# A change to a kernel

A Trainium2 kernel in raw Bass. Each change is traced through the code before it is run; then its result is given, and at the end why.

## The inputs

From the reference program:

~~~python
D_MODEL = 1024
BATCH = 1
SEQ = 512
DEPTH = 2
DEC_BATCH = 8
DEC_SEQ = 1
PAST_LEN = 4096
PAGE_SIZE = 128
F32 = jnp.float32
EPS = 1e-6
N_EVEN = (DEPTH + 1) // 2
N_ODD = DEPTH // 2
H_RET = 4
DK_RET = D_MODEL // 8
DV_RET = 2 * DK_RET
RET_CHUNK = 128
H_DIFF = 4
DH_DIFF = D_MODEL // 16
DV_DIFF = 2 * DH_DIFF
Q_BLOCK = 128
ROPE_THETA = 10000.0
RET_QK = H_RET * DK_RET
RET_V = H_RET * DV_RET
DIFF_QK = H_DIFF * 2 * DH_DIFF
DIFF_V = H_DIFF * DV_DIFF
EVEN_IN = 2 * RET_QK + 2 * RET_V + 2 * DIFF_QK + DIFF_V
EVEN_MIX = RET_V + DIFF_V
EVEN_SPLITS = (RET_QK, 2 * RET_QK, 2 * RET_QK + RET_V, 2 * RET_QK + 2 * RET_V,
               2 * RET_QK + 2 * RET_V + DIFF_QK, 2 * RET_QK + 2 * RET_V + 2 * DIFF_QK)
GMLP_E = 3 * D_MODEL
GMLP_GROUPS = 8
GMLP_CHUNK = 128
D_FF = 4 * D_MODEL
kernel_name = "hybrid_retention_diffattn_gmlp_decode_step"
~~~

The reference program's inputs, by name, type and shape:

~~~text
x_prompt: float32 [1, 512, 1024]
x_sample: float32 [8, 1, 1024]
state_ret: float32 [1, 8, 4, 128, 256]
cache_k: float32 [1, 320, 128, 4, 128]
cache_v: float32 [1, 320, 128, 4, 128]
page_table: int32 [8, 32]
rms_mix_g: float32 [2, 1024]
rms_ffn_g: float32 [2, 1024]
w_ffn_up: float32 [2, 1024, 4096]
w_ffn_down: float32 [2, 4096, 1024]
w_in_even: float32 [1, 1024, 4608]
w_out_even: float32 [1, 1536, 1024]
q_norm_g: float32 [1, 64]
k_norm_g: float32 [1, 64]
lam_q1: float32 [1, 64]
lam_k1: float32 [1, 64]
lam_q2: float32 [1, 64]
lam_k2: float32 [1, 64]
subln_g: float32 [1, 128]
w_in_odd: float32 [1, 1024, 6144]
ln_v_g: float32 [1, 3072]
ln_v_b: float32 [1, 3072]
w_s: float32 [1, 8, 128, 128]
b_s: float32 [1, 8, 128]
w_out_odd: float32 [1, 3072, 1024]
~~~

## The kernel

This version passes the check below. Parts that the changes do not touch are left out, as marked.

~~~python
import math
from contextlib import ExitStack
import concourse.bass as bass
import numpy as np
from concourse import mybir
DT = mybir.dt
F32, F32R, I32 = DT.float32, DT.float32r, DT.int32
ACT = mybir.ActivationFunctionType
ALU = mybir.AluOpType
AXX = mybir.AxisListType.X
P = 128
D = 1024
SEQ = 512
NS = 8
T = SEQ + NS
HALF = T // 2
KD = D // P
NT = SEQ // P
D_FF, E_G = 4096, 3072
PAST, PAGE = 4096, 128
NPAGES = PAST // PAGE
EPS = 1e-6
H = 4
DKR, DVR = 128, 256
DH = 64
# ... lines 26 to 28 left out
KC, CW = 4, 256
AHEAD = 3
N_IN, N_V = 18, 12
IN_COLS = ([3072 + CW * i for i in range(6)] + [CW * i for i in range(4)]
           + [c + CW * h for h in range(H) for c in (1024, 2048)])
PHASES = {}
def _phases():
    at = 0
# ... lines 37 to 40 left out
        PHASES[name] = (at, groups, macros)
# ... lines 42 to 46 left out
MID = ["up00", "up01", "u0", "u1", "up10", "up11"]
MID0 = {n: 2 * sum(PHASES[m][2] for m in MID[:i]) for i, n in enumerate(MID)}
GP = 2
# ... lines 50 to 56 stand in the diff
def kv_step(j):
    out = []
    if j < NG:
# ... lines 60 to 67 stand in the diff
        out.append(("soft3", j // GPS - 1))
    v = j - LAG
    if v >= 0:
# ... lines 71 to 76 stand in the diff
    for m in ROPED:
# ... lines 78 to 85 stand in the diff
        if 2 <= i < len(UNITS) + 2:
            after[at].append(("dB", i - 2))
# ... lines 88 to 93 left out
    for h in range(H):
        line = [(11 + 2 * h, t) for t in range(NT + 1)] + [(12 + 2 * h, 0)]
        for i, at in enumerate(line):
            if i >= 2:
                after[at].append(("rC", h, i - 2))
            if 1 <= i < NT + 1:
                after[at].append(("rB", h, i - 1))
# ... lines 101 to 111 stand in the diff
    return after
AFTER = plan()
ORDER = [s for m in range(N_IN + 1) for t in range(NT + 1) for s in AFTER[m, t]]
TURN_FILL = {s: i for i, s in enumerate([s for s in ORDER if s[0] in ("turn", "dB")])}
OUT_FILL = {s: i for i, s in enumerate([s for s in ORDER if s[0] in ("qb", "snew", "dB", "rB", "pvT")])}
def constants():
    f = np.float32
    i = np.arange(P)
    ident = np.eye(P, dtype=f)
    causal = np.greater_equal(i[None, :], i[:, None]).astype(f)
# ... lines 122 to 128 stand in the diff
    g = np.array(GAMMA, np.float64)
    xi = np.ones((P, NT + 1, H))
# ... lines 131 to 141 stand in the diff
def wait(eng, sem, value):
    if isinstance(value, int) and value <= 0:
        return
    eng.wait_ge(sem, value)
def repeat(eng, n, body, first=0, last=0):
    first = min(first, n)
# ... lines 148 to 163 left out
class Chain:
    def __init__(self, eng, sem):
        self.eng, self.sem, self.n = eng, sem, 0
    def __call__(self, ins):
        self.n += 1
        ins.then_inc(self.sem, 1)
        self.eng.wait_ge(self.sem, self.n)
class Chunk:
    def __init__(self, first, per, i, off):
        self.n = first + off + per * i
        self.slot = (first + off) % 4
        self.landed = 16 * ((first + off) // 2 + 1) + 8 * per * i
# ... lines 176 to 182 stand in the diff
            def __init__(self, start, end=None):
                self.at, self.end = (start + 31) & ~31, end or LIMIT
            def __call__(self, name, shape, dt=F32):
                tile = nc.alloc_sbuf_tensor_at(name, shape, dt, offset=self.at)
                self.at = (self.at + 4 * int(np.prod(shape[1:])) + 31) & ~31
                assert self.at <= self.end + 31, (name, self.at - self.end)
                return tile
        r = Region(nc.sbuf_base)
# ... lines 191 to 197 stand in the diff
        xg_hi = r("xg_hi", [P, KD, T], F32R)
        xg_lo = r("xg_lo", [P, KD, T], F32R)
        ones = r("ones", [P, P])
# ... lines 201 to 209 left out
        sq = r("sq", [P, 2, T])
        sqsum = r("sqsum", [P, T])
# ... lines 212 to 224 stand in the diff
        rkn = r("rkn", [P, NT, 512])
        pq = r("pq", [P, 2, 512])
# ... lines 227 to 230 left out
        dvn = r("dvn", [P, NT, 512])
        over2 = r.at
# ... lines 233 to 244 stand in the diff
        vst = r("vst", [81, P])
        r = Region(over1, over2)
# ... lines 247 to 263 left out
        OTs, pn, zp, vTs, snw = (tiny[:, 64 * i:64 * i + 64] for i in range(5))
        rr = tiny[:, 320:340]
        mxm, nmx, zz, rz, rsd, mv = (tiny[:, 340 + 2 * i:342 + 2 * i] for i in range(6))
        dn4, so4, so4r = tiny[:, 352:356], tiny[0:NS, 356:360], tiny[0:NS, 360:364]
# ... lines 268 to 274 stand in the diff
        tmp2 = r("tmp2", [P, 2, T])
        bst5 = r("bst5", [P, 5, N_V, 6])
# ... lines 277 to 291 left out
        wsr = r("wsr", [P, 8, P])
# ... lines 293 to 298 left out
        ps = ctx.enter_context(nc.psum_tensor("ps", [P, 8, 512], F32))
        NAT, PV, PAIR, TURN, OUT = (0, 1), (2, 3), (4, 5), 6, 7
# ... lines 301 to 304 left out
        def sem(name):
            return ctx.enter_context(nc.semaphore(name))
        const_loaded, x_loaded, vec_loaded, row_loaded, pt_loaded = (
            sem(n) for n in ("const_loaded", "x_loaded", "vec_loaded", "row_loaded", "pt_loaded"))
        raw_loaded = [sem(f"raw_loaded{i}") for i in range(2)]
        hi_made, lo_made, chunk_multiplied = sem("hi_made"), sem("lo_made"), sem("chunk_multiplied")
        xg_hi_made, xg_lo_made = sem("xg_hi_made"), sem("xg_lo_made")
        nat_ready, nat_read, acc_read = sem("nat_ready"), sem("nat_read"), sem("acc_read")
        sq_made, sq_summed = sem("sq_made"), sem("sq_summed")
        stat_ready, root_made, rstd_made = sem("stat_ready"), sem("root_made"), sem("rstd_made")
        mid_made, mid_hi_made, mid_lo_made, gelu_made = (
            sem(n) for n in ("mid_made", "mid_hi_made", "mid_lo_made", "gelu_made"))
        pro_turned, pro_copied, pro_root, pro_set = (sem(n) for n in ("pro_turned", "pro_copied", "pro_root", "pro_set"))
        lam_sums, lam_exps, lam_made = sem("lam_sums"), sem("lam_exps"), sem("lam_made")
        act_chain, dve_chain = sem("act_chain"), sem("dve_chain")
        turn_ready, turn_read, out_ready, out_read, pair_ready = (
            sem(n) for n in ("turn_ready", "turn_read", "out_ready", "out_read", "pair_ready"))
# ... lines 322 to 327 stand in the diff
        row_max, all_max, shifted, exped, o_copied, snew_rows = (
            sem(n) for n in ("row_max", "all_max", "shifted", "exped", "o_copied", "snew_rows"))
        d_max, d_exp, d_mixed, d_sq, d_ss, d_root, d_done = (
            sem(n) for n in ("d_max", "d_exp", "d_mixed", "d_sq", "d_ss", "d_root", "d_done"))
        r_masked, r_state, r_stats, r_root, r_done, ret_stored = (
            sem(n) for n in ("r_masked", "r_state", "r_stats", "r_root", "r_done", "ret_stored"))
        s_zeroed, s_turned, s_placed, k_masked, outer_ready, state_made, s_out = (
            sem(n) for n in ("s_zeroed", "s_turned", "s_placed", "k_masked", "outer_ready", "state_made", "s_out"))
# ... lines 336 to 343 left out
        ein_ready, ein_read, lnrow_used, gate_loaded, lnb_loaded = (
            sem(n) for n in ("ein_ready", "ein_read", "lnrow_used", "gate_loaded", "lnb_loaded"))
        y_turned, y_copied, stored = sem("y_turned"), sem("y_copied"), sem("stored")
        SCALE = float(DH) ** -0.5
# ... lines 348 to 357 left out
        def lo(dve, c):
            if isinstance(c.n, int) and c.n >= CHUNKS:
                return
            dve.wait_ge(hi_made, c.n + 1)
            dve.tensor_tensor(w_lo[:, c.slot], raw[:, c.slot % 2], w_hi[:, c.slot].bitcast(F32),
                              ALU.subtract).then_inc(lo_made, 1)
        def multiplied(name, mac):
            c0, groups, _ = PHASES[name]
# ... lines 366 to 368 left out
        def _(sp):
            sp.dma_start(cst[:, :], consts).then_inc(const_loaded, 16)
            for row, v in ((0, rms_mix_g), (16, rms_ffn_g), (32, ln_v_g), (56, ln_v_b), (80, subln_g)):
                n = int(np.prod(v.shape)) // P
                sp.dma_start(vst[row:row + n, :], v.rearrange("l (k p) -> (l k) p", p=P)).then_inc(vec_loaded, 16)
            sp.dma_start(xss[:, :], xs_dram).then_inc(x_loaded, 16)
            sp.dma_start(xst[:, :, :], x_prompt[0].rearrange("(t p) d -> p t d", p=P)).then_inc(x_loaded, 16)
            def chunk_in(c, w, g, at):
# ... lines 377 to 385 stand in the diff
                    for mm in range(per):
                        for g in range(groups):
                            chunk_in(Chunk(c0, groups * per, i, groups * mm + g), w, g, CW * per * i + CW * mm)
                repeat(sp, macros // per, step, first=1)
            def mlp(layer):
                for h in range(2):
                    stream(f"up{layer}{h}", w_ffn_up[layer][:, 2048 * h:2048 * h + 2048], 2)
                    stream(f"dn{layer}{h}", w_ffn_down[layer][2048 * h:2048 * h + 2048, :], 2)
            stream("oe", w_out_even[0], 4)
            mlp(0)
            stream("v", w_in_odd[0][:, E_G:2 * E_G], 2)
            for h in range(2):
                stream(f"u{h}", w_in_odd[0][:, 1536 * h:1536 * h + 1536], 2)
                stream(f"oo{h}", w_out_odd[0][1536 * h:1536 * h + 1536, :], 4)
            mlp(1)
# ... lines 401 to 408 stand in the diff
                sp.wait_ge(s0_stored[i], 16 * NS // 2)
        @block.gpsimd
        def _(pool):
            pool.memset(ones[:, :], 1.0).then_inc(pro_set, 1)
            pool.dma_start(ptb[:, :], page_table.rearrange("s n -> (s n)").unsqueeze(0)).then_inc(pt_loaded, 16)
            pool.dma_start(sug[:, :], subln_g[0].partition_broadcast(P)).then_inc(row_loaded, 16)
            for i, v in enumerate((q_norm_g, k_norm_g)):
# ... lines 416 to 439 stand in the diff
                if n == 0:
                    wait(pool, stat_ready, e - 1)
                    pool.tensor_copy(sqsum[:, :], sq[:, k % 2, :]).then_inc(sq_summed, 1)
                else:
                    pool.wait_ge(sq_summed, k)
                    pool.tensor_tensor(sqsum[:, :], sqsum[:, :], sq[:, k % 2, :], ALU.add).then_inc(sq_summed, 1)
# ... lines 446 to 479 left out
            for n in range(KD):
                add_square(1, n)
            mlp(0)
            for n in range(KD):
                add_square(2, n)
            pool.dma_start(wsr[:, :, :], w_s[0].rearrange("g t s -> t g s")).then_inc(gate_loaded, 16)
            pool.dma_start(bsB[:, :, :].rearrange("p g t -> p (g t)"),
                           b_s[0].rearrange("g t -> (g t)").partition_broadcast(P)).then_inc(gate_loaded, 16)
            pool.dma_start(w00[:, :], w_s[0][:, 0, 0].partition_broadcast(NS), allow_slow_non_contiguous=True
                           ).then_inc(gate_loaded, 16)
            pool.dma_start(lnrow[:, :], ln_v_g[0].partition_broadcast(NS)).then_inc(gate_loaded, 16)
# ... lines 491 to 498 left out
        def _(act):
# ... lines 500 to 522 left out
            def evacuate(m, t):
# ... lines 524 to 530 left out
                if m in ROPED:
                    i = ROPED.index(m)
# ... lines 533 to 539 stand in the diff
                    dst = dvn[:, t, cols] if t < NT else svs[:, cols]
                else:
                    h, gate = (m - 10) // 2, (m - 10) % 2
                    cols = slice(DVR * h, DVR * h + DVR)
                    if gate:
                        func = ACT.Silu
                        if t < NT:
                            wait(act, r_done, NT * (h - 1) + t + 1)
                        dst = sg[:, t, :] if t < NT else srg[:, cols]
                    else:
# ... lines 550 to 559 left out
                        dst = rv[:, 1 - h % 2, t, :] if t < NT else srv[:, cols]
                act.activation(dst, src, func, scale=rstdN[rows, t:t + 1]).then_inc(nat_read, 1)
            def act_step(step):
                kind, i = step[0], step[1] if len(step) > 1 else None
                if kind == "rope" and i < 4:
# ... lines 565 to 569 left out
                    act.activation(rr, rr, ACT.Sqrt, scale=1.0 / DH, bias=EPS).then_inc(rope_rooted, 1)
                elif kind == "turn":
                    hh = step[2]
                    act.wait_ge(turn_ready, TURN_FILL[step] + 1)
                    dst = {0: qT, 2: kT, 6: rqT, 8: rkT}[i & ~1][:, 2 * (i % 2) + hh, :]
                    act.activation(dst, ps[:, TURN, :], ACT.Copy).then_inc(turn_read, 1)
                    if i in (2, 3) and hh == 1:
# ... lines 577 to 583 stand in the diff
                elif kind == "qb":
                    wait(act, k_scored, GPS * (i - 1))
                    act.wait_ge(out_ready, OUT_FILL[step] + 1)
                    act.activation(Qb[:, i % 2, :], ps[:, OUT, :], ACT.Copy).then_inc(out_read, 1)
                elif kind == "snew":
                    act.wait_ge(out_ready, OUT_FILL[step] + 1)
# ... lines 590 to 601 stand in the diff
                    q = UNITS[i][0]
                    nk = P * (q + 1)
# ... lines 604 to 606 left out
                    for m in range(2):
                        e = act.activation(pq[:, m, 0:nk], ps[:, PAIR[m], 0:nk], ACT.Exp, bias=nmx[:, m:m + 1],
                                           scale=SCALE, accum_out=zz[:, m:m + 1])
# ... lines 610 to 724 left out
            c0, _, macros = PHASES["v"]
            def v_step(i):
                for mm in range(2):
# ... lines 728 to 732 left out
                    for t in range(NT + 1):
# ... lines 734 to 738 left out
                        dst = vn[:, t, span(CW * mac, CW)] if t < NT else vs[:, span(CW * mac, CW)]
                        act.activation(dst, ps[rows, t, 0:CW], ACT.Gelu, scale=rstdN[rows, t:t + 1]).then_inc(nat_read, 1)
# ... lines 741 to 744 left out
            act.wait_ge(R_ready, 1)
            act.activation(RB[:, 0:4, :], ps[:, 7, :].rearrange("p (g t) -> p g t", g=4), ACT.Copy)
# ... lines 747 to 753 stand in the diff
            mlp(1, 3, None)
            for k in range(KD):
# ... lines 756 to 758 left out
            for i in range(2):
                act.wait_ge(y_turned, KD + 1 + i)
                act.activation(yss[:, 512 * i:512 * i + 512], ps[0:NS, 4 + i, :], ACT.Copy).then_inc(y_copied, 1)
        @block.vector
        def _(dve):
# ... lines 764 to 785 left out
            def rope_step(m):
# ... lines 787 to 818 left out
                if not diff:
                    dec = (C["xi"] if m < 8 else C["kd"]).rearrange("p (t h) -> p t h", h=H)[:, :, 2 * (m % 2):2 * (m % 2) + 2]
# ... lines 821 to 826 stand in the diff
                dve.tensor_copy(row[:, cols], x[0:NS, NT, :]).then_inc(roped, 1)
            def dve_step(step):
                kind, i = step[0], step[1] if len(step) > 1 else None
                if kind == "rope":
# ... lines 831 to 865 stand in the diff
                    for m in range(2):
                        last = dve.tensor_reduce(mxm[:, m:m + 1], ps[:, PAIR[m], 0:nk], AXX, ALU.max)
                    chain(last)
                    wait(dve, d_exp, i)
                    dve.tensor_scalar(nmx, mxm, -SCALE, None, ALU.mult).then_inc(d_max, 1)
# ... lines 871 to 896 left out
                    dve.tensor_tensor(scm[:, :], ps[:, PAIR[0], 0:P], C["causal"], ALU.mult).then_inc(r_masked, 1)
# ... lines 898 to 915 left out
                elif kind == "rC":
# ... lines 917 to 920 left out
                    out = ro[:, n, DVR * h:DVR * h + DVR]
                    chain(dve.tensor_scalar(out, onat[:, :], mv[:, 0:1], rsd[:, 1:2], ALU.subtract, ALU.mult))
# ... lines 923 to 935 stand in the diff
            def mask_keys(s):
                wait(dve, outer_ready, s - 1)
                dve.tensor_scalar(kmask[:, s % 2, :], srk, ident[0:NS, s:s + 1], None, ALU.mult).then_inc(k_masked, 1)
# ... lines 939 to 1038 left out
                repeat(dve, macros // 2, step, first=1)
            def mlp(layer, e, following):
                expand(f"up{layer}0", False, e)
# ... lines 1042 to 1047 stand in the diff
            def v_step(i):
                for mm in range(2):
# ... lines 1050 to 1073 left out
            chain(dve.reciprocal(lnr, lnr))
            for t in range(NT):
                dve.tensor_scalar(vn[:, t, :], vn[:, t, :], mvN[:, 2 * t:2 * t + 1], lnr[:, t:t + 1], ALU.subtract, ALU.mult
                                  ).then_inc(v_normed, 1)
            chain(dve.tensor_scalar(vs[:, :], vs[:, :], mvN[0:NS, 8:9], lnr[0:NS, 4:5], ALU.subtract, ALU.mult))
            dve.wait_ge(gate_loaded, 16 * 4)
            dve.tensor_tensor(vs[:, :], vs[:, :], lnrow[:, :], ALU.mult).then_inc(lnrow_used, 1)
            chain(dve.tensor_tensor(dg[:, :, :], ident[0:NS, 0:NS].unsqueeze(1).broadcast_to([NS, 8, NS]),
                                    w00[:, :].unsqueeze(2).broadcast_to([NS, 8, NS]), ALU.mult))
            dve.wait_ge(R_copied, 1)
            def gate_block(c):
# ... lines 1085 to 1106 left out
        def _(pe):
# ... lines 1108 to 1122 left out
            def natural(m_chunks, t, bank):
                tok = slice(P * t, P * t + (P if t < NT else NS))
                out = ps[0:P if t < NT else NS, bank, 0:CW]
                for g in range(2):
                    for k in range(KC):
                        kk, slot = KC * g + k, m_chunks[g].slot
# ... lines 1129 to 1136 left out
            def pe_step(step):
                kind, i = step[0], step[1] if len(step) > 1 else None
# ... lines 1139 to 1146 left out
                elif kind == "qb":
                    pe.wait_ge(roped, 2)
                    wait(pe, out_read, OUT_FILL[step])
                    pe.matmul(ps[:, OUT, :], ident[0:NS, i:i + 1].broadcast_to([NS, P]), sqs, start=True, stop=True
                              ).then_inc(out_ready, 1)
                elif kind == "snew":
                    pe.wait_ge(snew_rows, 1)
                    wait(pe, out_read, OUT_FILL[step])
                    pe.matmul(ps[:, OUT, 0:64], ones[0:NS, :], sexp, start=True, stop=True).then_inc(out_ready, 1)
# ... lines 1156 to 1174 stand in the diff
                    q, h = UNITS[i]
                    nk = P * (q + 1)
                    if i == 0:
                        pe.wait_ge(turn_read, TURN_FILL["turn", 3, 1] + 1)
                    wait(pe, d_exp, i)
                    for m in range(2):
                        rows, out = slice(DH * m, DH * m + DH), ps[:, PAIR[m], 0:nk]
                        pe.matmul(out, qT[rows, h, P * q:P * q + P], kT[rows, h, 0:nk], start=True, stop=False,
                                  skip_group_check=True)
                        last = pe.matmul(ps[:, PAIR[m], nk - P:nk], ident, C["hide"], start=False, stop=True,
                                         skip_group_check=True)
# ... lines 1186 to 1301 left out
            def squares(e):
                pe.wait_ge(sq_summed, KD * e)
                pe.wait_ge(acc_read, BLOCK0[{1: "up00", 2: "u0", 3: "up10"}[e]])
                if e == 2:
                    for t in range(NT + 1):
                        rows = P if t < NT else NS
                        pe.matmul(ps[0:rows, 5, t:t + 1], sqsum[:, P * t:P * t + rows], ones[:, 0:1], start=True, stop=True,
                                  skip_group_check=True)
# ... lines 1310 to 1320 left out
            c0, _, macros = PHASES["v"]
            def v_step(i):
                for mm in range(2):
# ... lines 1324 to 1326 left out
                    for t in range(NT + 1):
                        if isinstance(mac, int) and mac == 0:
                            pe.wait_ge(xg_lo_made, KD * 3)
                            pe.wait_ge(acc_read, BLOCK0["u0"])
                        else:
                            pe.wait_ge(nat_read, 5 * mac + (5 * N_IN - 5 + t + 1))
                        natural(cs, t, t)
                        if isinstance(mac, int) and mac == 0 and t == 1:
                            squares(2)
            repeat(pe, macros // 2, v_step, first=1)
            pe.wait_ge(root_made, 2)
            pe.wait_ge(gate_loaded, 16 * 4)
            for g in range(8):
                last = turn(ps[:, 5 + g // 4, P * (g % 4):P * (g % 4) + P], wsr[:, g, :], P)
            last.then_inc(ws_turned, 1)
            pe.wait_ge(ws_masked, 1)
            pe.wait_ge(nat_read, 5 * (N_IN + N_V))
# ... lines 1344 to 1355 left out
            for c in range(24):
                last = pe.matmul(ps[:, 5, NS * c:NS * c + NS], vs[:, P * c:P * c + P], dg[:, c // 3, :], start=True, stop=True,
                                 skip_group_check=True)
# ... lines 1359 to 1377 left out
_INS = ["x_prompt", "x_sample", "state_ret", "cache_k", "cache_v", "page_table", "rms_mix_g", "rms_ffn_g", "w_ffn_up",
        "w_ffn_down", "w_in_even", "w_out_even", "q_norm_g", "k_norm_g", "lam_q1", "lam_k1", "lam_q2", "lam_k2", "subln_g",
        "w_in_odd", "ln_v_g", "ln_v_b", "w_s", "b_s", "w_out_odd"]
# ... lines 1381 to 1387 stand in the diff
        arrays[f"in_{name}"] = a
# ... lines 1389 to 1394 stand in the diff
~~~

## The check

Each version is built for the chip and then run in the instruction-level simulator with its race detector on. The run must end, and the outputs must be finite and agree with the reference within bounds. A version can fail by a data race, a semaphore race, a deadlock, NaN or inf, wrong values, a read of memory that it has not written, or a refusal by the build. The simulator fills memory that was never written with NaN and refuses most reads of bytes that still belong to an earlier tile.

## Change 1, to the kernel above

~~~diff
--- before.py
+++ after.py
@@ -50,7 +50,7 @@
 GPS = NPAGES // GP
 NG = NS * GPS
 LAG = GPS + 2
-KSLOTS, VSLOTS = 2, 2
+KSLOTS, VSLOTS = 3, 3
 STEPS = NG + LAG
 ROPED = (0, 1, 2, 3, 6, 7, 8, 9)
 UNITS = [(q, h) for q in range(NT) for h in range(H)]
@@ -60,8 +60,8 @@
         out.append(("K", j))
         if (j + 1) % GPS == 0:
             out.append(("soft1", j // GPS))
-            if j // GPS + 2 < NS:
-                out.append(("qb", j // GPS + 2))
+        if j >= GPS and j % GPS == 4 and j // GPS + 1 < NS:
+            out.append(("qb", j // GPS + 1))
     if j >= GPS and j % GPS == 0 and j // GPS <= NS:
         out.append(("soft2", j // GPS - 1))
     if j >= GPS and j % GPS == 1 and j // GPS <= NS:
@@ -71,6 +71,8 @@
         out.append(("V", v))
         if (v + 1) % GPS == 0:
             out.append(("pvT", v // GPS))
+    if 0 <= v + 1 < NG:
+        out.append(("split", v + 1))
     return out
 def plan():
     after = {(m, t): [] for m in range(N_IN + 1) for t in range(NT + 1)}
@@ -78,8 +80,8 @@
         after[m + 1, 0].append(("rope", m))
         after[m + 2, 0].append(("turn", m, 0))
         after[m + 2, 1].append(("turn", m, 1))
-    after[3, 1].append(("qb", 0))
-    after[3, 2].append(("qb", 1))
+    after[2, 3].append(("qb", 0))
+    after[2, 4].append(("qb", 1))
     after[4, 1].append(("snew",))
     slots = [(m, t) for m in range(6, 11) for t in range(NT + 1)]
     for i, at in enumerate(slots):
@@ -101,11 +103,12 @@
             if i < NT:
                 after[at].append(("rA", h, i))
     step = 0
-    for m in range(4, N_IN):
+    for m in range(3, N_IN):
         for t in range(NT + 1):
             for _ in range(2):
-                after[m, t] += kv_step(step)
-                step += 1
+                if step < STEPS:
+                    after[m, t] += kv_step(step)
+                    step += 1
     while step < STEPS:
         after[N_IN, NT] += kv_step(step)
         step += 1
@@ -122,7 +125,7 @@
     hide = np.where(i[None, :] > i[:, None], f(-1e30), f(0)).astype(f)
     pos = np.concatenate([np.arange(SEQ), np.full(P, PAST)]).astype(f)
     def tables(d):
-        inv = (f(1.0) / np.power(f(10000.0), np.arange(0, d, 2, dtype=f) / f(d)).astype(f)).astype(f)
+        inv = (f(1.0) / np.power(10000.0, np.arange(0, d, 2) / d).astype(f)).astype(f)
         ang = (pos[:, None] * inv[None, :]).astype(f)
         return tuple(fn(ang).astype(f).reshape(NT + 1, P, d // 2).transpose(1, 0, 2).reshape(P, -1)
                      for fn in (np.cos, np.sin))
@@ -131,11 +134,12 @@
     kd = np.full((P, NT + 1, H), DKR ** -0.5)
     xi[:, :NT] = (g[None, :] ** (i[:, None] + 1.0))[:, None]
     kd[:, :NT] *= (g[None, :] ** -(i[:, None] + 1.0))[:, None]
-    parts = [ident, causal, hide, *tables(DKR), *tables(DH), xi.reshape(P, -1).astype(f), kd.reshape(P, -1).astype(f)]
+    fold = np.equal(i[:, None] % NS, np.arange(NS)[None, :]).astype(f)
+    parts = [ident, causal, hide, fold, *tables(DKR), *tables(DH), xi.reshape(P, -1).astype(f), kd.reshape(P, -1).astype(f)]
     return np.concatenate(parts, axis=1).astype(f)
 CONST_AT = {}
 NCONST = 0
-for _n, _w in (("ident", P), ("causal", P), ("hide", P), ("cosr", 5 * 64), ("sinr", 5 * 64), ("cosd", 5 * 32),
+for _n, _w in (("ident", P), ("causal", P), ("hide", P), ("fold", NS), ("cosr", 5 * 64), ("sinr", 5 * 64), ("cosd", 5 * 32),
                ("sind", 5 * 32), ("xi", 20), ("kd", 20)):
     CONST_AT[_n] = (NCONST, _w)
     NCONST += _w
@@ -176,7 +180,7 @@
 def build(nc, x_prompt, x_sample, state_ret, cache_k, cache_v, page_table, rms_mix_g, rms_ffn_g, w_ffn_up, w_ffn_down,
           w_in_even, w_out_even, q_norm_g, k_norm_g, lam_q1, lam_k1, lam_q2, lam_k2, subln_g, w_in_odd, ln_v_g,
           ln_v_b, w_s, b_s, w_out_odd, consts,
-          y_prompt, y_sample, ret_prompt, ret_sample, k_prompt, v_prompt, k_sample, v_sample, gv_sample):
+          y_prompt, y_sample, ret_prompt, ret_sample, k_prompt, v_prompt, k_sample, v_sample, gv_sample, x_kept):
     with ExitStack() as ctx:
         LIMIT = nc.sbuf_usable_end
         class Region:
@@ -191,7 +195,9 @@
         cst = r("cst", [P, NCONST])
         C = {n: cst[:, a:a + w] for n, (a, w) in CONST_AT.items()}
         ident = C["ident"]
+        x_at = r.at
         xT = r("xT", [P, KD, T])
+        x_end = r.at
         raw = r("raw", [P, 2, KC, CW])
         w_hi = r("w_hi", [P, 4, KC, CW], F32R)
         w_lo = r("w_lo", [P, 4, KC, CW], F32R)
@@ -212,13 +218,15 @@
         base = r.at
         r = Region(shared, base)
         swp = r("swp", [P, 5, CW])
-        osb = r("osb", [NS, 512])
+        osb = r("osb", [2 * NS, 512])
         gqk = r("gqk", [P, 2, DH])
         sug = r("sug", [P, P])
         r = Region(base)
-        kbuf = r("kbuf", [P, KSLOTS, GP, 512])
-        vbuf = r("vbuf", [P, VSLOTS, GP, 512])
-        Sc = r("Sc", [P, 3, NPAGES + 1, 8])
+        vat = r.at + (KSLOTS - 1) * GP * 2048
+        kbuf = [r(f"kbuf{i}", [P, GP, 512]) for i in range(KSLOTS - 1)]
+        vbuf = [r(f"vbuf{i}", [P, GP, 512]) for i in range(VSLOTS - 1)]
+        Sc = r("Sc", [P, 2, NPAGES + 1, 8])
+        Ps = r("Ps", [P, 2, NPAGES, 2 * NS], F32R)
         Qb = r("Qb", [P, 2, 512])
         rqT = r("rqT", [P, H, SEQ])
         rkT = r("rkT", [P, H, SEQ])
@@ -233,12 +241,21 @@
         stg = r("stg", [P, 3, 5, CW])
         r.at = over2 + 4 * 4096
         end2 = r.at
-        smp = r("smp", [NS, 5, 512])
-        sqs, sks, svs, srq, srk = (smp[:, i, :] for i in range(5))
-        tiny = r("tiny", [P, 560])
+        smp = r("smp", [NS, 4, 512])
+        sqs, sks, svs, srq = (smp[:, i, :] for i in range(4))
+        srk = sks
+        tiny = r("tiny", [P, 490])
         doN = r("doN", [P, NT, 512])
         srg = r("srg", [NS, 1024])
         ptb = r("ptb", [1, NS * NPAGES], I32)
+        r = Region(x_at, x_end)
+        kbuf.append(r(f"kbuf{KSLOTS - 1}", [P, GP, 512]))
+        vbuf.append(r(f"vbuf{VSLOTS - 1}", [P, GP, 512]))
+        v_hi = r("v_hi", [P, 2, GP, 512], F32R)
+        r = Region(vat)
+        v_lo = [r(f"v_lo{i}", [P, GP, 512], F32R) for i in range(VSLOTS - 1)]
+        r = Region(x_at + GP * 2048, x_end)
+        v_lo.append(r(f"v_lo{VSLOTS - 1}", [P, GP, 512], F32R))
         r = Region(over1, over2)
         xst = r("xst", [P, NT, D])
         xss = r("xss", [NS, D])
@@ -268,7 +285,7 @@
         bst, bso, mvo = tiny[:, 364:370], tiny[0:NS, 370:394], tiny[0:NS, 394:402]
         mx8, mxa = tiny[:, 402:410], tiny[:, 410:418]
         snat, sexp = tiny[0:NS, 418:426], tiny[0:NS, 426:490]
-        zi = tiny[:, 490:554]
+        zi = tiny[:, 426:490]
         fo, fq, fr = snw[:, 0:32], snw[:, 32:64], zp[:, 0:32]
         r = Region(base)
         tmp1 = r("tmp1", [P, 2, T])
@@ -322,6 +339,8 @@
         k_loaded = [sem(f"k_loaded{i}") for i in range(KSLOTS)]
         v_loaded = [sem(f"v_loaded{i}") for i in range(VSLOTS)]
         k_scored, v_used = sem("k_scored"), sem("v_used")
+        v_hi_made, v_lo_made, p_hi_made, p_lo_made = (sem(n) for n in ("v_hi_made", "v_lo_made", "p_hi_made", "p_lo_made"))
+        x_saved, x_back = sem("x_saved"), sem("x_back")
         rope_squared, rope_summed, rope_rooted, roped = (
             sem(n) for n in ("rope_squared", "rope_summed", "rope_rooted", "roped"))
         k_stored, v_stored = sem("k_stored"), sem("v_stored")
@@ -377,9 +396,45 @@
                 wait(sp, lo_made, c.n - 1)
                 rows = w.rearrange("(g k p) n -> g p k n", k=KC, p=P)[g]
                 sp.dma_start(raw[:, c.slot % 2], rows[:, :, span(at, CW)]).then_inc(raw_loaded[c.slot % 2], 16)
-            for m, col in enumerate(IN_COLS):
-                for g in range(2):
-                    chunk_in(Chunk(0, 0, 0, 2 * m + g), w_in_even[0], g, col)
+            def page(dst, cache, s, n, done):
+                at = s * NPAGES + n
+                pg = sp.value_load(ptb[0:1, at:at + 1], min_val=0, max_val=cache.shape[1] - 1)
+                sp.dma_start(dst, cache[0][bass.ds(pg, 1)].rearrange("a t h d -> (a t) (h d)")).then_inc(done, 16)
+            def keys_in(j):
+                wait(sp, k_scored, j - KSLOTS + 1)
+                for i in range(GP):
+                    page(kbuf[j % KSLOTS][:, i, :], cache_k, j // GPS, GP * (j % GPS) + i, k_loaded[j % KSLOTS])
+            def values_in(v):
+                wait(sp, v_used, v - VSLOTS + 1)
+                for i in range(GP):
+                    page(vbuf[v % VSLOTS][:, i, :], cache_v, v // GPS, GP * (v % GPS) + i, v_loaded[v % VSLOTS])
+            def in_chunk(c):
+                if c < 2 * N_IN:
+                    chunk_in(Chunk(0, 0, 0, c), w_in_even[0], c % 2, IN_COLS[c // 2])
+            for c in range(AHEAD + 2):
+                in_chunk(c)
+            sp.wait_ge(pro_copied, 10)
+            sp.dma_start(x_kept, xT[:, :, :]).then_inc(x_saved, 16)
+            sp.wait_ge(pt_loaded, 16)
+            for j in range(KSLOTS - 1):
+                keys_in(j)
+            sp.wait_ge(xg_lo_made, KD)
+            sp.wait_ge(x_saved, 16)
+            keys_in(KSLOTS - 1)
+            for v in range(VSLOTS):
+                values_in(v)
+            for m in range(N_IN + 1):
+                for t in range(NT + 1):
+                    if m < N_IN and t in (1, 3):
+                        in_chunk(2 * m + AHEAD + 2 + t // 2)
+                    for step in AFTER[m, t]:
+                        if step[0] == "K" and step[1] + KSLOTS < NG:
+                            keys_in(step[1] + KSLOTS)
+                        if step[0] == "V" and step[1] + VSLOTS < NG:
+                            values_in(step[1] + VSLOTS)
+            sp.wait_ge(v_used, NG)
+            sp.wait_ge(k_scored, NG)
+            sp.dma_start(xT[:, :, :], x_kept).then_inc(x_back, 16)
             def stream(name, w, per):
                 c0, groups, macros = PHASES[name]
                 def step(i):
@@ -401,8 +456,8 @@
             sp.wait_ge(y_copied, 10)
             sp.dma_start(y_prompt[0].rearrange("(t p) d -> p t d", p=P), yst[:, :, :]).then_inc(stored, 16)
             sp.dma_start(y_sample.rearrange("s l d -> s (l d)"), yss[:, :]).then_inc(stored, 16)
-            sp.wait_ge(stored, 16 * 5)
-            sp.wait_ge(k_stored, 32)
+            sp.wait_ge(stored, 16 * 4)
+            sp.wait_ge(k_stored, 48)
             sp.wait_ge(v_stored, 16)
             sp.wait_ge(ret_stored, 16 * H)
             for i in range(2):
@@ -416,24 +471,21 @@
                 pool.dma_start(gqk[:, i, :], v[0].partition_broadcast(P)).then_inc(row_loaded, 16)
             for i, v in enumerate((lam_q1, lam_q2, lam_k1, lam_k2)):
                 pool.dma_start(pq[:, 0, DH * i:DH * i + DH], v[0].partition_broadcast(P)).then_inc(row_loaded, 16)
-            pool.wait_ge(pt_loaded, 16)
-            def page(dst, cache, s, n, done):
-                at = s * NPAGES + n
-                pg = pool.value_load(ptb[0:1, at:at + 1], min_val=0, max_val=cache.shape[1] - 1)
-                pool.dma_start(dst, cache[0][bass.ds(pg, 1)].rearrange("a t h d -> (a t) (h d)")).then_inc(done, 16)
-            for j in range(STEPS):
-                if j < NG:
-                    wait(pool, k_scored, j - KSLOTS + 1)
-                    for i in range(GP):
-                        page(kbuf[:, j % KSLOTS, i, :], cache_k, j // GPS, GP * (j % GPS) + i, k_loaded[j % KSLOTS])
-                if j >= GPS and j % GPS == 0 and j // GPS <= NS:
-                    pool.wait_ge(row_max, j // GPS)
-                    pool.partition_all_reduce(mxa, mx8, P, bass.bass_isa.ReduceOp.max).then_inc(all_max, 1)
-                v = j - LAG + 1
-                if 0 <= v < NG:
-                    wait(pool, v_used, v - VSLOTS + 1)
-                    for i in range(GP):
-                        page(vbuf[:, v % VSLOTS, i, :], cache_v, v // GPS, GP * (v % GPS) + i, v_loaded[v % VSLOTS])
+            pool.wait_ge(lo_made, AHEAD)
+            for m in range(N_IN + 1):
+                if m < N_IN:
+                    lo(pool, Chunk(0, 0, 0, 2 * m + AHEAD))
+                for t in range(NT + 1):
+                    for kind, i, *_ in [s + (0,) for s in AFTER[m, t]]:
+                        if kind == "soft1":
+                            pool.wait_ge(row_max, i + 1)
+                            pool.partition_all_reduce(mxa, mx8, P, bass.bass_isa.ReduceOp.max).then_inc(all_max, 1)
+                        elif kind == "split":
+                            pool.wait_ge(v_hi_made, i + 1)
+                            pool.tensor_tensor(v_lo[i % VSLOTS][:, :, :], vbuf[i % VSLOTS][:, :, :],
+                                               v_hi[:, i % 2].bitcast(F32), ALU.subtract).then_inc(v_lo_made, 1)
+                if m < N_IN:
+                    lo(pool, Chunk(0, 0, 0, 2 * m + 1 + AHEAD))
             def add_square(e, n):
                 k = KD * (e - 1) + n
                 pool.wait_ge(sq_made, k + 1)
@@ -533,7 +585,7 @@
                     if t == 0 and i >= 3:
                         act.wait_ge(turn_ready, TURN_FILL["turn", ROPED[i - 3], 1] + 1)
                         if ROPED[i - 3] in (2, 3):
-                            act.wait_ge(k_stored, 32)
+                            act.wait_ge(k_stored, 48)
                     dst = stg[rows, i % 3, t, :]
                 elif m in (4, 5):
                     cols = slice(CW * (m - 4), CW * (m - 4) + CW)
@@ -577,7 +629,7 @@
                         act.dma_start(k_prompt[0, 0].rearrange("(t p) h d -> p t (h d)", p=P)[:, :, CW * (i - 2):CW * (i - 1)],
                                       stg[:, i % 3, 0:NT, :]).then_inc(k_stored, 16)
                     if i == 3 and hh == 1:
-                        act.dma_start(k_sample[0].rearrange("s l h d -> s (l h d)"), sks).then_inc(stored, 16)
+                        act.dma_start(k_sample[0].rearrange("s l h d -> s (l h d)"), sks).then_inc(k_stored, 16)
                     if i == 6 and hh == 0:
                         act.dma_start(v_prompt[0, 0].rearrange("(t p) h d -> p t (h d)", p=P), dvn[:, :, :]).then_inc(v_stored, 16)
                         act.dma_start(v_sample[0].rearrange("s l h d -> s (l h d)"), svs).then_inc(stored, 16)
@@ -590,12 +642,20 @@
                     act.activation(snw, ps[:, OUT, 0:64], ACT.Copy).then_inc(out_read, 1)
                 elif kind == "soft2":
                     act.wait_ge(shifted, i + 1)
-                    act.activation(Sc[:, i % 3], Sc[:, i % 3], ACT.Exp, scale=SCALE).then_inc(exped, 1)
+                    act.activation(Sc[:, i % 2], Sc[:, i % 2], ACT.Exp, scale=SCALE).then_inc(exped, 1)
+                elif kind == "soft3":
+                    act.wait_ge(exped, i + 1)
+                    wait(act, v_used, GPS * (i - 1))
+                    act.activation(Ps[:, i % 2, :, 0:NS], Sc[:, i % 2, 0:NPAGES, :], ACT.Copy).then_inc(p_hi_made, 1)
+                elif kind == "split":
+                    act.wait_ge(v_loaded[i % VSLOTS], 16 * GP * (i // VSLOTS + 1))
+                    wait(act, v_used, i - 1)
+                    act.activation(v_hi[:, i % 2], vbuf[i % VSLOTS][:, :, :], ACT.Copy).then_inc(v_hi_made, 1)
                 elif kind == "pvT":
                     act.wait_ge(v_used, GPS * (i + 1))
                     if i:
                         act.wait_ge(out_ready, OUT_FILL["pvT", i - 1] + 1)
-                    act.activation(osb[:, :], ps[0:NS, PV[i % 2], :], ACT.Copy).then_inc(o_copied, 1)
+                    act.activation(osb[:, :], ps[0:2 * NS, PV[i % 2], :], ACT.Copy).then_inc(o_copied, 1)
                     act.wait_ge(out_ready, OUT_FILL[step] + 1)
                     act.activation(OTs[:, 8 * i:8 * i + 8], ps[:, OUT, 0:8], ACT.Copy).then_inc(out_read, 1)
                 elif kind == "dE":
@@ -747,7 +807,7 @@
             act.activation(RB[:, 4:8, :], ps[:, 0, :].rearrange("p (g t) -> p g t", g=4), ACT.Copy).then_inc(R_copied, 1)
             act.wait_ge(vs_done, 1)
             act.dma_start(gv_sample[0].rearrange("s l e -> s (l e)"), vs[:, :]).then_inc(stored, 16)
-            act.wait_ge(stored, 48)
+            act.wait_ge(stored, 32)
             for h in range(2):
                 expand(f"u{h}", True, g_hi)
                 project(f"oo{h}", 4, 3 if h else None)
@@ -821,6 +881,8 @@
                     x4 = x.rearrange("p t (h c) -> p t h c", h=2)
                     chain(dve.tensor_tensor(x4, x4, dec.unsqueeze(3).broadcast_to([P, 5, 2, DKR]), ALU.mult))
                 cols = slice(CW * (m % 2), CW * (m % 2) + CW)
+                if m == 8:
+                    dve.wait_ge(k_stored, 48)
                 if m >= 8:
                     dve.tensor_copy(rkn[:, :, cols], x[:, 0:NT, :])
                 row = {0: sqs, 2: sks, 6: srq, 8: srk}[m & ~1]
@@ -831,35 +893,38 @@
                     rope_step(i)
                 elif kind == "snew":
                     dve.wait_ge(roped, 4)
-                    chain(dve.tensor_tensor(osb[:, :], sqs, sks, ALU.mult))
-                    chain(dve.tensor_reduce(snat, osb[:, :].rearrange("p (a b) -> p a b", b=DH), AXX, ALU.add))
+                    chain(dve.tensor_tensor(osb[0:NS, :], sqs, sks, ALU.mult))
+                    chain(dve.tensor_reduce(snat, osb[0:NS, :].rearrange("p (a b) -> p a b", b=DH), AXX, ALU.add))
                     dve.tensor_tensor(sexp.rearrange("p (s c) -> p s c", s=NS), snat.unsqueeze(1).broadcast_to([NS, NS, 8]),
                                       ident[0:NS, 0:NS].unsqueeze(2).broadcast_to([NS, NS, 8]), ALU.mult).then_inc(snew_rows, 1)
                 elif kind == "K":
                     s, g, slot = i // GPS, i % GPS, i % KSLOTS
                     if g == 0:
                         dve.wait_ge(out_read, OUT_FILL["qb", s] + 1)
-                        wait(dve, v_used, GPS * (s - 2))
+                        wait(dve, p_lo_made, s - 1)
                     dve.wait_ge(k_loaded[slot], 16 * GP * (i // KSLOTS + 1))
-                    kk = kbuf[:, slot]
+                    kk = kbuf[slot][:, :, :]
                     chain(dve.tensor_tensor(kk, kk, Qb[:, s % 2, :].unsqueeze(1).broadcast_to([P, GP, 512]), ALU.mult))
-                    dve.tensor_reduce(Sc[:, s % 3, GP * g:GP * g + GP, :].rearrange("p a b -> p (a b)"),
+                    dve.tensor_reduce(Sc[:, s % 2, GP * g:GP * g + GP, :].rearrange("p a b -> p (a b)"),
                                       kk.rearrange("p a (b c) -> p (a b) c", c=DH), AXX, ALU.add).then_inc(k_scored, 1)
                 elif kind == "soft1":
                     dve.wait_ge(k_scored, GPS * (i + 1))
                     dve.wait_ge(out_read, OUT_FILL["snew",] + 1)
-                    chain(dve.tensor_copy(Sc[:, i % 3, NPAGES, :], snw[:, 8 * i:8 * i + 8]))
+                    chain(dve.tensor_copy(Sc[:, i % 2, NPAGES, :], snw[:, 8 * i:8 * i + 8]))
                     wait(dve, all_max, i)
-                    dve.tensor_reduce(mx8, Sc[:, i % 3].rearrange("p n c -> p c n"), AXX, ALU.max).then_inc(row_max, 1)
+                    dve.tensor_reduce(mx8, Sc[:, i % 2].rearrange("p n c -> p c n"), AXX, ALU.max).then_inc(row_max, 1)
                 elif kind == "soft2":
                     dve.wait_ge(all_max, i + 1)
-                    dve.tensor_tensor(Sc[:, i % 3], Sc[:, i % 3], mxa.unsqueeze(1).broadcast_to([P, NPAGES + 1, 8]),
+                    dve.tensor_tensor(Sc[:, i % 2], Sc[:, i % 2], mxa.unsqueeze(1).broadcast_to([P, NPAGES + 1, 8]),
                                       ALU.subtract).then_inc(shifted, 1)
                 elif kind == "soft3":
                     dve.wait_ge(exped, i + 1)
-                    dve.tensor_copy(pn[:, 8 * i:8 * i + 8], Sc[:, i % 3, NPAGES, :])
-                    chain(dve.tensor_reduce(zp[:, 8 * i:8 * i + 8], Sc[:, i % 3, 0:NPAGES, :].rearrange("p n c -> p c n"),
-                                            AXX, ALU.add))
+                    dve.tensor_copy(pn[:, 8 * i:8 * i + 8], Sc[:, i % 2, NPAGES, :])
+                    dve.tensor_reduce(zp[:, 8 * i:8 * i + 8], Sc[:, i % 2, 0:NPAGES, :].rearrange("p n c -> p c n"),
+                                      AXX, ALU.add)
+                    dve.wait_ge(p_hi_made, i + 1)
+                    dve.tensor_tensor(Ps[:, i % 2, :, NS:2 * NS], Sc[:, i % 2, 0:NPAGES, :],
+                                      Ps[:, i % 2, :, 0:NS].bitcast(F32), ALU.subtract).then_inc(p_lo_made, 1)
                 elif kind == "dA":
                     nk = P * (UNITS[i][0] + 1)
                     dve.wait_ge(pair_ready, i + 1)
@@ -923,13 +988,9 @@
                     dve.wait_ge(nat_read, 5 * (11 + 2 * h) + n + 1)
                     dve.tensor_tensor(out, out, sg[:, n, :], ALU.mult).then_inc(r_done, 1)
             for m in range(N_IN + 1):
-                if m < N_IN:
-                    lo(dve, Chunk(0, 0, 0, 2 * m + AHEAD))
                 for t in range(NT + 1):
                     for step in AFTER[m, t]:
                         dve_step(step)
-                if m < N_IN:
-                    lo(dve, Chunk(0, 0, 0, 2 * m + 1 + AHEAD))
             dve.wait_ge(v_used, NG)
             dve.wait_ge(r_done, NT * H)
             dve.memset(qTm[:, :, :], 0.0).then_inc(s_zeroed, 1)
@@ -1042,6 +1103,8 @@
                 project(f"dn{layer}0", 2)
                 expand(f"up{layer}1", False)
                 project(f"dn{layer}1", 2, following)
+            dve.wait_ge(lo_made, 2 * N_IN + AHEAD)
+            dve.wait_ge(x_back, 16)
             project("oe", 4, 1)
             mlp(0, 1, 2)
             c0, _, macros = PHASES["v"]
@@ -1156,19 +1219,21 @@
                 elif kind == "V":
                     s, g, slot = i // GPS, i % GPS, i % VSLOTS
                     if g == 0:
-                        pe.wait_ge(exped, s + 1)
+                        pe.wait_ge(p_lo_made, s + 1)
                         wait(pe, o_copied, s - 1)
-                    pe.wait_ge(v_loaded[slot], 16 * GP * (i // VSLOTS + 1))
+                    pe.wait_ge(v_lo_made, i + 1)
                     for p in range(GP):
                         n = GP * g + p
-                        last = pe.matmul(ps[0:NS, PV[s % 2], :], Sc[:, s % 3, n, :], vbuf[:, slot, p, :],
-                                         start=n == 0, stop=n == NPAGES - 1)
+                        out, pp = ps[0:2 * NS, PV[s % 2], :], Ps[:, s % 2, n, :]
+                        pe.matmul(out, pp, v_hi[:, i % 2, p, :], start=n == 0, stop=False, skip_group_check=True)
+                        last = pe.matmul(out, pp, v_lo[slot][:, p, :], start=False, stop=n == NPAGES - 1,
+                                         skip_group_check=True)
                     last.then_inc(v_used, 1)
                 elif kind == "pvT":
                     pe.wait_ge(o_copied, i + 1)
                     wait(pe, out_read, OUT_FILL[step])
                     for h in range(H):
-                        last = pe.matmul(ps[:, OUT, 2 * h:2 * h + 2], osb[:, P * h:P * h + P], ident[0:NS, 2 * h:2 * h + 2],
+                        last = pe.matmul(ps[:, OUT, 2 * h:2 * h + 2], osb[:, P * h:P * h + P], C["fold"][0:2 * NS, 2 * h:2 * h + 2],
                                          start=True, stop=True)
                     last.then_inc(out_ready, 1)
                 elif kind == "dA":
@@ -1381,7 +1446,7 @@
 def kernel(**inputs):
     import concourse.bacc as bacc
     from concourse.bass_utils import run_bass_kernel_spmd
-    nc = bacc.Bacc("TRN2", target_bir_lowering=False, num_devices=1, dynamic_dma_scratch_size=2048)
+    nc = bacc.Bacc("TRN2", target_bir_lowering=False, num_devices=1, dynamic_dma_scratch_size=1024)
     arrays, args = {}, []
     for name in _INS + ["consts"]:
         a = np.ascontiguousarray(inputs[name]) if name in inputs else constants()
@@ -1389,6 +1454,7 @@
         args.append(nc.dram_tensor(f"in_{name}", a.shape, mybir.dt.from_np(a.dtype), kind="ExternalInput").ap())
     for i, shape in enumerate(_OUTS):
         args.append(nc.dram_tensor(f"out_{i}", shape, F32, kind="ExternalOutput").ap())
+    args.append(nc.dram_tensor("x_kept", (P, KD, T), F32, kind="Internal").ap())
     build(nc, *args)
     r = run_bass_kernel_spmd(nc, [arrays], core_ids=[0])
     return tuple(r.results[0][f"out_{i}"] for i in range(len(_OUTS)))
~~~

### Trace

1. The hunks in order.
 - `KSLOTS, VSLOTS` go from 2 to 3.
 - `kv_step` moves `qb` and adds `("split", v + 1)`.
 - `plan` moves `qb` 0 and 1, and starts the kv steps at m = 3.
 - The constants gain `fold` (8 columns) and an altered `inv`.
 - `build` gains the DRAM tensor `x_kept`.
 - SBUF: third page slots and `v_hi` lie over `xT`, `v_lo` lies over `vbuf`, `Sc` has 2 slots, `Ps` is new, `srk = sks`, and `zi` lies over `sexp`.
 - Semaphores added: `v_hi_made`, `v_lo_made`, `p_hi_made`, `p_lo_made`, `x_saved`, `x_back`.
 - SP: page loads move here from the Pool queue, interleaved with weight chunks, and `xT` is saved and restored.
 - Pool: now does `lo` for the input phase, the max reductions and the value splits.
 - ACT: `soft3` and `split` are added. `k_stored` becomes 48 and `stored` drops by 16.
 - DVE: `soft3` makes the low half of `Ps`, `lo` leaves the loop, and it waits for `lo_made` and `x_back`.
 - PE: `V` becomes two float32r matmuls per page into 16 rows, and `pvT` folds them.
 - DMA scratch goes to 1024.

2. SBUF overlays. `GP` is 2, so a page slot is 2*512*4 = 4096 bytes. `vat` is base + 8192, exactly where `vbuf[0]` starts, so `v_lo[0..1]` coincide with `vbuf[0..1]`. In `xT` (8*520*4 = 16640 bytes) stand kbuf2 at 0, vbuf2 at 4096 and `v_hi` at 8192 to 16384. `v_lo[2]` starts at 4096, on vbuf2. The overlays fit.

3. Space. `Sc` falls from 3168 to 2112 bytes, `Ps` adds 4096, `fold` adds 32, `smp` drops 2048, and `tiny` drops from 2240 to 1984 after rounding. Net growth is 3040 + 32 - 2048 - 256 = 768 bytes. The scratch setting falls by 1024. Growth is small and the total cannot be formed from the printed lines.

4. Can `xT` be overwritten while it is needed? SP saves it after `sp.wait_ge(pro_copied, 10)`, and loads pages over it only after `xg_lo_made` reaches KD and `x_saved` reaches 16. The restore waits for `v_used` and `k_scored` at NG, and DVE waits on `x_back` before `project("oe", ...)`. The prologue lines that define the count 10 are left out.

5. Value ring. `values_in(v)` waits `v_used >= v - 2`, so the page three earlier has been multiplied. ACT's `split` i waits `v_used >= i - 1`, so `v_hi` slot i % 2 has been consumed. Pool waits `v_hi_made >= i + 1` before subtracting in place, and PE waits `v_lo_made >= i + 1`. Each reuse is covered.

6. Score ring. K for s ≥ 2 waits `p_lo_made >= s - 1`, so soft3 of s - 2 has read `Sc[s % 2]`; that DVE step itself waited for `p_hi_made`, covering ACT's read. `Ps` reuse waits `v_used >= 16(i - 1)`. `Qb` reuse for i at step 16(i-1)+4 waits `k_scored >= 16(i-1)`, already met. These close.

7. `srk = sks`: DVE at m = 8 waits `k_stored >= 48`, which counts two k_prompt DMAs and k_sample, all three full. `stored` now has v_sample, gv_sample and two y transfers: 4*16 at the end, and 32 after gv_sample. The counts agree. `zi` over `sexp`: DVE's `soft1` waits for `out_read` of `snew`, after PE has read `sexp`; the line writing `zi` is left out.

8. Weight chunks at the start. SP issues chunks 0 to 4 first; chunk 4 waits `lo_made >= 3`, which the untouched prologue supplies (Pool itself waits `lo_made >= AHEAD`). At m SP issues 2m+5 and 2m+6. At m = 0, chunk 5 waits `lo_made >= 4`, met by Pool's `lo` of chunk 3. At m = 8, chunk 21 waits 20, met by Pool's `lo` of chunk 19. The middle of the loop supplies itself.

9. Weight chunks at the end. `if c < 2 * N_IN` stops SP at chunk 35. Chunk 35 is issued at m = 15, t = 1; chunks 36 to 38 belong to `stream("oe", ...)`. That call comes only after `sp.wait_ge(v_used, NG)` and `sp.wait_ge(k_scored, NG)`, and NG = 8*16 = 128. Does Pool need chunk 36 before `v_used` can reach 128?

10. Pool at m = 16 runs, after its t loop, `lo(pool, Chunk(0, 0, 0, 2 * m + 1 + AHEAD))`, which is chunk 36. `lo` does `dve.wait_ge(hi_made, c.n + 1)`, so `hi_made >= 37`. Producing that needs raw chunk 36 in SBUF. The early return is only for `c.n >= CHUNKS`; DVE's new `dve.wait_ge(lo_made, 2 * N_IN + AHEAD)` asks for 39, that is AHEAD plus the loop's 36, so chunks 36 to 38 are meant to be done in this loop.

11. Which splits remain after that point? LAG = 18, STEPS = 146. Steps go two per (m, t), ten per m, from m = 3: m = 3 holds steps 0 to 9, m = 10 holds 70 to 79, m = 16 holds 130 to 139, and m = 17 holds 140 to 145. Split index is j - 17, so step 139 gives split 122 and steps 140 to 144 give splits 123 to 127. These five come after `lo` of chunk 36 in Pool's program order.

12. Following the wait round.
 - PE's V(123) waits `v_lo_made >= 124`, while Pool has issued only splits 0 to 122, so `v_lo_made` stops at 123.
 - `v_used` therefore stops at no more than 123.
 - SP's `wait_ge(v_used, 128)` does not pass, so chunk 36 is not issued.
 - `hi_made` cannot reach 37, and Pool does not leave `lo(36)`.

 The cycle is Pool, PE, SP, then the ACT cast, then Pool. No timing alters it, since the waits stand in fixed order on each queue. Before the change SP had no wait on `v_used` between the input chunks and `oe`.

13. Other places. Both `V` operands are float32r. The accumulation opens with `start=n == 0` on the `v_hi` product, and the rest have `start=False`, as the Trainium skill's PSUM page requires, so a single group holds the bank. Rows 0-7 carry the high and 8-15 the low part of P, and `fold` (i % 8) sums both in `pvT`. `inv` in double rounds slightly differently, a small effect.

14. Weighing. Rings, counts and overlays examined close, apart from the left-out prologue. The circular wait at Pool m = 16 is certain on every schedule. The forecast is that the run stops, with SP held on `v_used` and Pool held on `hi_made`.

Verdict before the run: it deadlocks (chance of passing: 4 in 100).

### Result

The version was refused by the build.

~~~text
ValueError: DMA of tensor wsr_124 needs 1024 descriptors, 65 per DMA engine including its semaphore entry when spread over all 16 engines; the Pool's descriptor ring holds 62 data descriptors plus one semaphore entry per engine, so at most 992 data descriptors in all. One descriptor moves the last dimension of the access pattern, a run of 128 element(s) of 4 bytes, and the other dimensions repeat it 1024 times in total (access pattern [[1024, 128], [128, 8], [1, 128]]). Split this dma_start into several smaller ones (along the last dimension for a long row, along the first for many rows).
  line 1458, in kernel: build(nc, *args)
  line 465, in build: @block.gpsimd
  line 537, in _: pool.dma_start(wsr[:, :, :], w_s[0].rearrange("g t s -> t g s")).then_inc(gate_loaded, 16)
~~~

## Trying a fix

The message names the Pool's `wsr` load: 8 groups times 128 rows make 1024 descriptors, 64 data plus one semaphore entry on each of 16 engines. The ring holds 62 data descriptors, 992 in all. `dynamic_dma_scratch_size=1024` set this off. Halves of 512 fit and keep the space; a wait between them on a new semaphore keeps every `gate_loaded` count. Two circular waits behind the refusal are mended too. Trace steps 10 to 12 give one: chunks 36 and 37 must precede SP's `v_used` wait, and 38 goes with them. The other contradicts step 8: at m = 5, t = 3, chunk 16 needs Pool's `lo` of 14, which follows splits 11 and 12, while SP has issued values only to 10. Issuing both chunks after the round's pages frees it.

~~~diff
--- before.py
+++ after.py
@@ -341,5 +341,5 @@
         k_scored, v_used = sem("k_scored"), sem("v_used")
         v_hi_made, v_lo_made, p_hi_made, p_lo_made = (sem(n) for n in ("v_hi_made", "v_lo_made", "p_hi_made", "p_lo_made"))
-        x_saved, x_back = sem("x_saved"), sem("x_back")
+        x_saved, x_back, wsr_half = sem("x_saved"), sem("x_back"), sem("wsr_half")
         rope_squared, rope_summed, rope_rooted, roped = (
             sem(n) for n in ("rope_squared", "rope_summed", "rope_rooted", "roped"))
@@ -412,4 +412,6 @@
                 if c < 2 * N_IN:
                     chunk_in(Chunk(0, 0, 0, c), w_in_even[0], c % 2, IN_COLS[c // 2])
+                elif c < 2 * N_IN + AHEAD:
+                    chunk_in(Chunk(0, 0, 0, c), w_out_even[0], c - 2 * N_IN, 0)
             for c in range(AHEAD + 2):
                 in_chunk(c)
@@ -426,6 +428,4 @@
             for m in range(N_IN + 1):
                 for t in range(NT + 1):
-                    if m < N_IN and t in (1, 3):
-                        in_chunk(2 * m + AHEAD + 2 + t // 2)
                     for step in AFTER[m, t]:
                         if step[0] == "K" and step[1] + KSLOTS < NG:
@@ -433,4 +433,7 @@
                         if step[0] == "V" and step[1] + VSLOTS < NG:
                             values_in(step[1] + VSLOTS)
+                if m < N_IN:
+                    in_chunk(2 * m + AHEAD + 2)
+                    in_chunk(2 * m + AHEAD + 3)
             sp.wait_ge(v_used, NG)
             sp.wait_ge(k_scored, NG)
@@ -441,4 +444,6 @@
                     for mm in range(per):
                         for g in range(groups):
+                            if name == "oe" and groups * mm + g < AHEAD:
+                                continue
                             chunk_in(Chunk(c0, groups * per, i, groups * mm + g), w, g, CW * per * i + CW * mm)
                 repeat(sp, macros // per, step, first=1)
@@ -535,5 +540,7 @@
             for n in range(KD):
                 add_square(2, n)
-            pool.dma_start(wsr[:, :, :], w_s[0].rearrange("g t s -> t g s")).then_inc(gate_loaded, 16)
+            pool.dma_start(wsr[:, 0:4, :], w_s[0].rearrange("g t s -> t g s")[:, 0:4, :]).then_inc(wsr_half, 16)
+            pool.wait_ge(wsr_half, 16)
+            pool.dma_start(wsr[:, 4:8, :], w_s[0].rearrange("g t s -> t g s")[:, 4:8, :]).then_inc(gate_loaded, 16)
             pool.dma_start(bsB[:, :, :].rearrange("p g t -> p (g t)"),
                            b_s[0].rearrange("g t -> (g t)").partition_broadcast(P)).then_inc(gate_loaded, 16)
~~~

Each half of `wsr` takes 33 entries per engine, so the build should pass that line. SP's end-of-round chunks wait only for `lo` work of the same round, whose pages are already issued, and chunks 36 to 38 leave before the restore. The skip rests on `oe` likely starting at chunk 36, with 1536 / 512 = 3 groups and one unrolled step. The place of ACT's casts is left out, and the overlays are still unrun, so a further fault is quite possible. Chance of passing: 66 in 100.

The patched version passed the check.

The run confirms the build, the end of the run and the outputs; the patched version was not run on a chip. It cures the refusal and keeps the halved scratch. No run tested the chunk moves or the `wsr_half` wait alone. Together the halves take 66 entries per engine, more than the 63 that the ring holds. Chunks now go out after the round's pages. The skip in `oe` guessed at left-out lines for its first chunk and step count.

## Why change 1 failed

The rule that decides the refusal comes from the message: a DMA issued from Pool must fit the Pool's descriptor ring. The Trainium skill's DMA page agrees that one descriptor moves one contiguous run. Before the change the same `wsr` line stood under `dynamic_dma_scratch_size=2048` and was accepted; that ring's capacity is not printed.

For the waits, the rule is that a queue which supplies several consumers must not wait for work that needs its own later entries. By the printed lines SP breaks it twice. It waits in the middle of a round for a `lo` that Pool does after all the round's splits, though some of the values are not yet issued. At the end it waits for `v_used` at NG before it sends chunk 36.

Before the change these lines were protected by the split of work: DVE did `lo`, no value split stood between, and the page loads went out on the Pool queue, apart from SP's weight chunks. No run showed either circular wait, since the refusal came first.

On a chip. The build refuses this version, so no program exists and nothing reaches a chip.

The trace in hindsight. Step 3 went wrong. It wrote "The scratch setting falls by 1024" and took the setting only as space gained, without asking which Pool DMAs must fit in the scratch. Step 13, "Other places", passed that hunk by as well.

Step 8 went wrong too. "The middle of the loop supplies itself" rests on chunk 21 at m = 8, which needs `lo` of chunk 19 from the start of the round. Chunk 22, sent at t = 3, needs `lo` of chunk 20, which Pool does at the end of the round after splits that lack values. By the printed lines SP would stop this way at m = 5, long before the place that step 12 names.

Step 14 ranked the wait cycle first, but a refusal by the build comes before any wait is executed. Its "certain on every schedule" for Pool m = 16 is wrong too, since by the printed lines the stop at m = 5 would keep the queues from getting there. Steps 9 to 11 hold by the printed lines, and that cycle was a likely fault behind the one at m = 5. It was never run by itself; the patched version has neither cycle, since its run ended.

To carry over. When a change shrinks `dynamic_dma_scratch_size`, count the descriptors of every DMA issued from Pool, untouched ones included: the runs of the last dimension divided by the engines used, plus the semaphore entry, against what the smaller ring holds. When one queue feeds both weights and pages, follow every one of its waits through a whole round, not only the first of each round.
